# A change to a kernel

A Trainium2 kernel in Tile. Each change is traced through the code before it is run; then its result is given, and at the end why.

## The inputs

From the reference program:

~~~python
D_MODEL = 1024
BATCH = 1
SEQ = 2048
DEPTH = 2
CHUNK = 64
N_META = 16
EPS = 1e-6
N_EVEN = (DEPTH + 1) // 2
N_ODD = DEPTH // 2
CONV_W = 4
LRU_WIDTH = D_MODEL
LRU_BLOCKS = 4
LRU_BLOCK = LRU_WIDTH // LRU_BLOCKS
RG_LRU_C = 8.0
SSD_WIDTH = D_MODEL
SSD_HEAD_DIM = 64
SSD_HEADS = SSD_WIDTH // SSD_HEAD_DIM
SSD_GROUPS = 2
SSD_HPG = SSD_HEADS // SSD_GROUPS
SSD_STATE = 128
SSD_CHUNK = CHUNK
SSD_CONV_DIM = SSD_WIDTH + 2 * SSD_GROUPS * SSD_STATE
EVEN_SPLITS = (LRU_WIDTH, 2 * LRU_WIDTH, 2 * LRU_WIDTH + SSD_WIDTH,
               2 * LRU_WIDTH + SSD_WIDTH + SSD_CONV_DIM)
EVEN_IN = 2 * LRU_WIDTH + SSD_WIDTH + SSD_CONV_DIM + SSD_HEADS
EVEN_MIX = LRU_WIDTH + SSD_WIDTH
SB_HEADS = 16
SB_HEAD_DIM = D_MODEL // SB_HEADS
SB_WIDTH = SB_HEADS * SB_HEAD_DIM
SB_BLOCK = 128
ODD_IN = 4 * SB_WIDTH
kernel_name = 'hybrid_rglru_ssd_stickbreaking_meta'
~~~

The reference program's inputs, by name, type and shape:

~~~text
x: float32 [1, 2048, 1024]
meta: float32 [16, 1024]
even_norm: float32 [1, 1024]
even_w_in: float32 [1, 1024, 4624]
lru_conv_w: float32 [1, 4, 1024]
lru_conv_b: float32 [1, 1024]
lru_w_a: float32 [1, 4, 256, 256]
lru_b_a: float32 [1, 1024]
lru_w_x: float32 [1, 4, 256, 256]
lru_b_x: float32 [1, 1024]
lru_lambda: float32 [1, 1024]
ssd_conv_w: float32 [1, 4, 1536]
ssd_conv_b: float32 [1, 1536]
ssd_dt_bias: float32 [1, 16]
ssd_a_log: float32 [1, 16]
ssd_d: float32 [1, 16]
ssd_norm: float32 [1, 1024]
even_w_out: float32 [1, 2048, 1024]
odd_norm: float32 [1, 1024]
odd_w_in: float32 [1, 1024, 4096]
odd_w_out: float32 [1, 1024, 1024]
final_norm: float32 [1024]
~~~

## The kernel

This version passes the check below. Parts that the changes do not touch are left out, as marked.

~~~python
from contextlib import ExitStack
import concourse.bass as bass
import concourse.tile as tile
from concourse import mybir
from concourse.masks import make_identity
from concourse._compat import with_exitstack
F32 = mybir.dt.float32
F32R = mybir.dt.float32r
F16 = mybir.dt.float16
I32 = mybir.dt.int32
AF = mybir.ActivationFunctionType
ALU = mybir.AluOpType
AX = mybir.AxisListType
PSUM = bass.MemoryType.PSUM
DRAM = bass.MemoryType.DRAM
P = 128
D = 1024
KT = 8
NM = 16
SEQ = 2048
L = NM + SEQ
EPS = 1e-6
HEADS = 16
EXP_MASK = 0x7F800000
TILES = [(0, NM)] + [(NM + P * i, P) for i in range(SEQ // P)]
NT = len(TILES)
# ... lines 27 to 29 left out
def trunk_kernel(ctx: ExitStack, tc: tile.TileContext, a: dict, out: bass.AP, stop=None):
    nc = tc.nc
    V, S, G, T = nc.vector, nc.scalar, nc.gpsimd, nc.tensor
    def pool(name, bufs=1, side="left", space=None, stack=None):
        kw = dict(name=name, bufs=bufs, reuse_waits="tile")
        if space is not None:
            kw["space"] = space
        if side == "right":
            kw["side"] = "right"
        return (stack or ctx).enter_context(tc.tile_pool(**kw))
    dram = pool("dram", space=DRAM)
    const = pool("const")
    slab = pool("slab")
    small = pool("small", bufs=3)
    x, meta = a["x"], a["meta"]
    w_in0 = a["even_w_in"][0]
# ... lines 46 to 48 left out
    ya_d = dram.tile([2, P, KT, L], F16, name="ya_d")
    xbc_d = dram.tile([P, 12, L], F32, name="xbc_d")
    z_d = dram.tile([L, D], F32, name="z_d")
    ac_d = dram.tile([HEADS, NT, P], F32, name="ac_d")
    h1_d = dram.tile([L, D], F32, name="h1_d")
    o_d = dram.tile([P, KT, SEQ], F32, name="o_d")
    ident = const.tile([P, P], F32, name="ident")
    make_identity(nc, ident)
    ones = const.tile([P, P], F32, name="ones")
    V.memset(ones, 1.0)
    tri = const.tile([P, P], F32, name="tri")
    G.affine_select(out=tri, in_=ones, pattern=[[1, P]], compare_op=ALU.is_ge,
                    fill=0.0, base=0, channel_multiplier=-1)
    nhalf = const.tile([P, 1], F32, name="nhalf")
    V.memset(nhalf, -0.5)
    uh = slab.tile([P, KT, L], F16, name="uh")
    ul = slab.tile([P, KT, L], F16, name="ul")
    def rows(t):
        t0, n = TILES[t]
        return meta if t == 0 else x[0, t0 - NM:t0 - NM + n, :]
    def pow2_floor(dst, src):
        V.tensor_scalar(out=dst, in0=src, scalar1=1e-30, scalar2=None, op0=ALU.max)
        V.tensor_scalar(out=dst.bitcast(I32), in0=dst.bitcast(I32), scalar1=EXP_MASK,
                        scalar2=None, op0=ALU.bitwise_and)
    def rstd_of(ss, n, width, k=1.0):
        r = small.tile([P, 1], F32, name="rstd")
        V.tensor_scalar(out=r[:n], in0=ss[:n], scalar1=1.0 / (width * k * k),
                        scalar2=EPS / (k * k), op0=ALU.mult, op1=ALU.add)
        G.tensor_tensor(out=r[:n], in0=r[:n], in1=nhalf[:n], op=ALU.pow)
        return r
    def scaled_gain(p, src, name):
        row = p.tile([P, D], F32, name=name)
        nc.sync.dma_start(out=row, in_=src.rearrange("(o n) -> o n", o=1).to_broadcast([P, D]))
        m = small.tile([P, 1], F32, name="gm")
        V.tensor_reduce(out=m, in_=row, op=ALU.max, axis=AX.X, apply_absolute_value=True)
        p2 = small.tile([P, 1], F32, name="gp")
        pow2_floor(p2, m)
        r = small.tile([P, 1], F32, name="gr")
        V.reciprocal(out=r, in_=p2)
        V.tensor_scalar(out=row, in0=row, scalar1=r, scalar2=512.0, op0=ALU.mult, op1=ALU.mult)
# ... lines 89 to 101 stand in the diff
            self.groups, self.raws, self.ready = groups, {}, {}
        def load(self, i):
            if i >= len(self.groups):
                return
            src = self.groups[i]
            n = src.shape[1]
            raw = self.wp.tile([P, KT, self.width], F32, name="wraw", bufs=2)
            nc.sync.dma_start(out=raw[:, :, :n], in_=src.rearrange("(k p) c -> p k c", p=P))
            self.raws[i] = raw, n
        def scale(self, i):
            if i >= len(self.groups):
                return
            raw, n = self.raws[i]
            m = small.tile([P, 1], F32, name="wm")
            V.tensor_reduce(out=m, in_=raw[:, :, :n], op=ALU.max, axis=AX.XY, apply_absolute_value=True)
            ps = self.ps.tile([P, 1], F32, name="wps", tag="misc")
            T.matmul(ps, ones, m, start=True, stop=True)
            p2 = small.tile([P, 1], F32, name="wp2")
            pow2_floor(p2, ps)
            s = small.tile([P, 1], F32, name="ws")
            V.reciprocal(out=s, in_=p2)
            V.tensor_scalar(out=s, in0=s, scalar1=16384.0, scalar2=None, op0=ALU.mult)
            c = small.tile([P, 1], F32, name="wc", bufs=4)
            V.tensor_scalar(out=c, in0=p2, scalar1=self.inv_u, scalar2=1.0 / 16384.0,
                            op0=ALU.mult, op1=ALU.mult)
            self.ready[i] = s, c
        def split(self, i):
            if i >= len(self.groups):
                return
            raw, n = self.raws.pop(i)
            s, c = self.ready[i]
            hi = self.wp.tile([P, KT, self.width], F16, name="whi", bufs=2)
            lo = self.wp.tile([P, KT, self.width], F16, name="wlo", bufs=2)
            S.activation(out=hi[:, :, :n], in_=raw[:, :, :n], func=AF.Copy, scale=s)
            V.scalar_tensor_tensor(out=lo[:, :, :n], in0=raw[:, :, :n], scalar=s, in1=hi[:, :, :n],
                                   op0=ALU.mult, op1=ALU.subtract)
            self.ready[i] = hi, lo, c
        def take(self, i):
            return self.ready.pop(i)
    def mm3(ps, lhs, rhs, nk, start=True, stop=True):
        lh, ll = lhs
        rh, rl = rhs
        for k in range(nk):
            T.matmul(ps, lh(k), rh(k), start=start and k == 0, stop=False)
            T.matmul(ps, lh(k), rl(k), start=False, stop=False)
            T.matmul(ps, ll(k), rh(k), start=False, stop=stop and k == nk - 1)
    def softplus(p, xin, dst, n, rows_=P):
        shape = list(xin.shape)
        t = [p.tile([P] + shape[1:], F32, name=f"sp{n}{i}") for i in range(3)]
        e, s2, q = [v[:rows_] for v in t]
        V.scalar_tensor_tensor(out=e, in0=xin, scalar=-1.0, in1=xin, op0=ALU.mult, op1=ALU.max)
        S.activation(out=e, in_=e, func=AF.Exp, scale=-1.0)
        V.tensor_scalar(out=q, in0=e, scalar1=2.0, scalar2=None, op0=ALU.add)
        V.reciprocal(out=q, in_=q)
        V.tensor_tensor(out=e, in0=e, in1=q, op=ALU.mult)
        V.tensor_tensor(out=s2, in0=e, in1=e, op=ALU.mult)
        V.tensor_scalar(out=q, in0=s2, scalar1=1.0 / 17, scalar2=None, op0=ALU.mult)
        for d in (15, 13, 11, 9, 7, 5, 3):
            V.scalar_tensor_tensor(out=q, in0=q, scalar=1.0 / d, in1=s2, op0=ALU.add, op1=ALU.mult)
        V.scalar_tensor_tensor(out=q, in0=q, scalar=1.0, in1=e, op0=ALU.add, op1=ALU.mult)
        V.tensor_scalar(out=e, in0=xin, scalar1=0.0, scalar2=None, op0=ALU.max)
        V.scalar_tensor_tensor(out=dst, in0=q, scalar=2.0, in1=e, op0=ALU.mult, op1=ALU.add)
    prm = const.tile([P, KT, 9], F32, name="prm")
    scv = const.tile([P, 12, 5], F32, name="scv")
# ... lines 166 to 197 stand in the diff
            if src is not None:
                nc.sync.dma_start(out=pr[i:i + src.shape[0]], in_=src)
# ... lines 200 to 210 stand in the diff
        nl = p01.tile([P, KT], F32, name="nl")
        V.tensor_scalar(out=nl, in0=prm[:, :, 7], scalar1=-1.0, scalar2=None, op0=ALU.mult)
# ... lines 213 to 235 stand in the diff
            (lambda k: hi[:, k, h * P:(h + 1) * P], lambda k: lo[:, k, h * P:(h + 1) * P]),
            (lambda k: uh[:, k, c0:c0 + n], lambda k: ul[:, k, c0:c0 + n]), KT)
        return ps
    def conv_block(p, ps, c0, n, cvec, wv, bv, wlast, xprev, dst, defer):
        xin = p.tile([P, 3 + CW], F32, name="xin", bufs=3)
        S.activation(out=xin[:, 3:3 + n], in_=ps[:, :n], func=AF.Copy, scale=cvec)
        if xprev is None:
            V.memset(xin[:, 0:3], 0.0)
        else:
            px, pn = xprev
            V.tensor_copy(out=xin[:, 0:3], in_=px[:, pn:pn + 3])
        S.activation(out=dst[:, c0:c0 + n], in_=ps[:, :n], func=AF.Identity, scale=wlast, bias=bv)
        for j in range(3):
# ... lines 249 to 309 stand in the diff
            hi, lo, c = ready.pop(gi)
            lx = []
            for h in range(2):
                kt = 2 * j + h
                wl = small.tile([P, 1], F32, name="wl")
                V.tensor_scalar(out=wl, in0=prm[:, kt, 3:4], scalar1=c, scalar2=None, op0=ALU.mult)
                lxt = lr.tile([P, L], F32, name="lx", bufs=2)
                lx.append(lxt)
                xp = None
                for ci, (c0, n) in enumerate(CHUNKS):
                    ps = feature_chunk(hi, lo, h, c0, n)
                    xp = conv_block(lr, ps, c0, n, c, prm[:, kt, 0:3], prm[:, kt, 4:5], wl, xp, lxt, None)
                    if h == 0 and ci == 2:
                        prep_scale(gi + 1)
                        prep_split(gi + 1)
                        prep_load(gi + 2)
# ... lines 326 to 328 left out
            gi += 1
            hi, lo, c = ready.pop(gi)
            gw = []
            for nm in ("lru_w_a", "lru_w_x"):
                graw = lr.tile([P, 2, 256], F32, name="graw", bufs=1)
                nc.sync.dma_start(out=graw, in_=a[nm][0, j].rearrange("(k p) c -> p k c", p=P))
                gh = lr.tile([P, 2, 256], F32R, name="gh", bufs=2)
                gl = lr.tile([P, 2, 256], F32R, name="gl", bufs=2)
                S.activation(out=gh, in_=graw, func=AF.Copy)
                V.tensor_tensor(out=gl, in0=graw, in1=gh.bitcast(F32), op=ALU.subtract)
                gw.append((gh, gl))
            R = [lr.tile([P, L], F32, name="R", bufs=2) for _ in range(2)]
            I = [lr.tile([P, L], F32, name="I", bufs=2) for _ in range(2)]
            H = [lr.tile([P, L], F32, name="H", bufs=2) for _ in range(2)]
            for ci, (c0, n) in enumerate(CHUNKS):
                xh = lr.tile([P, 2, CW], F32R, name="xh", bufs=2)
                xl = lr.tile([P, 2, CW], F32R, name="xl", bufs=2)
                for h in range(2):
                    S.activation(out=xh[:, h, :n], in_=lx[h][:, c0:c0 + n], func=AF.Copy)
                    V.tensor_tensor(out=xl[:, h, :n], in0=lx[h][:, c0:c0 + n],
                                    in1=xh[:, h, :n].bitcast(F32), op=ALU.subtract)
                for h in range(2):
                    kt = 2 * j + h
                    for w, dst, bi in ((gw[0], R, 5), (gw[1], I, 6)):
                        ps = psA.tile([P, CW], F32, name="acc", bufs=5)
                        mm3(ps[:, :n],
                            (lambda k: w[0][:, k, h * P:(h + 1) * P], lambda k: w[1][:, k, h * P:(h + 1) * P]),
                            (lambda k: xh[:, k, :n], lambda k: xl[:, k, :n]), 2)
                        S.activation(out=dst[h][:, c0:c0 + n], in_=ps[:, :n], func=AF.Sigmoid,
                                     bias=prm[:, kt, bi:bi + 1])
                    V.tensor_tensor(out=I[h][:, c0:c0 + n], in0=I[h][:, c0:c0 + n],
                                    in1=lx[h][:, c0:c0 + n], op=ALU.mult)
            def chain(h, kt, R, I, H):
                q = lr.tile([P, L // 2], F32, name="q", bufs=1)
                yield
                S.activation(out=H[h], in_=R[h], func=AF.Tanh, scale=psp[:, kt:kt + 1])
                S.activation(out=R[h], in_=R[h], func=AF.Exp, scale=nsp[:, kt:kt + 1])
                yield
                for s in range(2):
                    sl_ = slice(s * L // 2, (s + 1) * L // 2)
                    S.activation(out=q, in_=R[h][:, sl_], func=AF.Square)
                    V.scalar_tensor_tensor(out=H[h][:, sl_], in0=q, scalar=1.0, in1=H[h][:, sl_],
                                           op0=ALU.add, op1=ALU.mult)
                    yield
                S.activation(out=H[h], in_=H[h], func=AF.Sqrt)
# ... lines 374 to 376 left out
                V.tensor_tensor_scan(out=H[h], data0=R[h], data1=I[h], initial=0.0,
                                     op0=ALU.mult, op1=ALU.add)
# ... lines 379 to 382 left out
            for h in range(2):
                kt = 2 * j + h
                for ci, (c0, n) in enumerate(CHUNKS):
                    ps = feature_chunk(hi, lo, h, c0, n)
                    sg = lr.tile([P, CW], F32, name="sg", bufs=2)
                    S.activation(out=sg[:, :n], in_=ps[:, :n], func=AF.Silu, scale=c)
                    V.tensor_tensor(out=H[h][:, c0:c0 + n], in0=H[h][:, c0:c0 + n], in1=sg[:, :n], op=ALU.mult)
                    if h == 0 and ci == 2:
                        prep_scale(gi + 1)
                        prep_split(gi + 1)
                        prep_load(gi + 2)
                m = small.tile([P, 1], F32, name="ym")
                V.tensor_reduce(out=m, in_=H[h], op=ALU.max, axis=AX.X, apply_absolute_value=True)
                p2 = small.tile([P, 1], F32, name="yp")
                pow2_floor(p2, m)
                s = small.tile([P, 1], F32, name="ysx")
                V.reciprocal(out=s, in_=p2)
                V.tensor_scalar(out=s, in0=s, scalar1=16384.0, scalar2=None, op0=ALU.mult)
                V.tensor_scalar(out=ysc[:, kt:kt + 1], in0=p2, scalar1=1.0 / 16384.0, scalar2=None, op0=ALU.mult)
                y16 = I[h].bitcast(F16)
                yh, yl = y16[:, 0:L], y16[:, L:2 * L]
                S.activation(out=yh, in_=H[h], func=AF.Copy, scale=s)
                V.scalar_tensor_tensor(out=yl, in0=H[h], scalar=s, in1=yh, op0=ALU.mult, op1=ALU.subtract)
                G.dma_start(out=ya_d[0, :, kt, :], in_=yh)
                G.dma_start(out=ya_d[1, :, kt, :], in_=yl)
# ... lines 408 to 413 stand in the diff
        for j in range(6):
            hi, lo, c = ready.pop(gi)
            for h in range(2):
                b = 2 * j + h
                wl = small.tile([P, 1], F32, name="wl")
                V.tensor_scalar(out=wl, in0=scv[:, b, 3:4], scalar1=c, scalar2=None, op0=ALU.mult)
                cv = xb.tile([P, L], F32, name="cv", bufs=2)
                xp = None
                for ci, (c0, n) in enumerate(CHUNKS):
                    ps = feature_chunk(hi, lo, h, c0, n)
                    xp = conv_block(xb, ps, c0, n, c, scv[:, b, 0:3], scv[:, b, 4:5], wl, xp, cv, None)
                    if h == 0 and ci == 2:
                        prep_scale(gi + 1)
                        prep_split(gi + 1)
                        prep_load(gi + 2)
                S.activation(out=cv, in_=cv, func=AF.Silu)
                G.dma_start(out=xbc_d[:, b, :], in_=cv)
            gi += 1
        woh = wo.tile([P, 16, D], F16, name="woh")
        wol = wo.tile([P, 16, D], F16, name="wol")
        wmx = small.tile([P, 16], F32, name="wmx")
        def wo_pass1(k):
            wr = xb.tile([P, D], F32, name="wr", bufs=3)
# ... lines 437 to 439 left out
        wst = const.tile([P, 16], F32, name="wst")
        woc = const.tile([P, 1], F32, name="woc")
        def wo_scale():
            m = small.tile([P, 1], F32, name="wm")
            V.tensor_reduce(out=m, in_=wmx, op=ALU.max, axis=AX.X)
            ps = psA.tile([P, 1], F32, name="wps", tag="misc")
            T.matmul(ps, ones, m, start=True, stop=True)
            p2 = small.tile([P, 1], F32, name="wp2")
            pow2_floor(p2, ps)
            s = small.tile([P, 1], F32, name="ws")
# ... lines 450 to 452 left out
        def wo_pass2(k):
            wr = xb.tile([P, D], F32, name="wr", bufs=3)
            nc.sync.dma_start(out=wr, in_=w_out0[k * P:(k + 1) * P, :])
            S.activation(out=woh[:, k, :], in_=wr, func=AF.Copy, scale=wst[:, k:k + 1])
            V.scalar_tensor_tensor(out=wol[:, k, :], in0=wr, scalar=wst[:, k:k + 1], in1=woh[:, k, :],
                                   op0=ALU.mult, op1=ALU.subtract)
        bg.extend([lambda k=k: wo_pass1(k) for k in range(16)])
        bg.append(wo_scale)
        bg.extend([lambda k=k: wo_pass2(k) for k in range(16)])
        for j in range(4):
            hi, lo, c = ready.pop(gi)
            for t in range(NT):
                t0, n = TILES[t]
                ps = psA.tile([P, CW], F32, name="acc", bufs=5)
                mm3(ps[:n, :256],
                    (lambda k: uh[:, k, t0:t0 + n], lambda k: ul[:, k, t0:t0 + n]),
                    (lambda k: hi[:, k, :], lambda k: lo[:, k, :]), KT)
                zt = xb.tile([P, 256], F32, name="zt", bufs=3)
                S.activation(out=zt[:n], in_=ps[:n, :256], func=AF.Silu, scale=c[:n])
                G.dma_start(out=z_d[t0:t0 + n, 256 * j:256 * j + 256], in_=zt[:n])
                if t == 8:
                    prep_scale(gi + 1)
                    prep_split(gi + 1)
                    prep_load(gi + 2)
                step(1)
            gi += 1
        while bg:
            step()
    sA.close()
    with ExitStack() as sb:
        pb = pool("pb", bufs=2, stack=sb)
        pb1 = pool("pb1", bufs=1, stack=sb)
        qb = pool("qb", bufs=1, space=PSUM, stack=sb)
        g1row, inv1 = scaled_gain(pb1, a["odd_norm"][0], "g1")
        stt = []
        for g in range(2):
# ... lines 489 to 495 stand in the diff
            return ap.rearrange("p (h d) -> p h d", d=64)
        B = {}
        def loads_a(t):
            t0, n = TILES[t]
            b = B[t] = {}
# ... lines 501 to 510 stand in the diff
            b = B[t]
            b["sz"] = pb.tile([P, D], F32, name="sz", bufs=1)
            nc.sync.dma_start(out=b["sz"][:n], in_=z_d[t0:t0 + n, :])
        def load_y(t):
            t0, n = TILES[t]
            b = B[t]
            b["ya"] = pb.tile([P, 2, KT, P], F16, name="ya", bufs=1)
            nc.sync.dma_start(out=b["ya"][:, 0, :, :n], in_=ya_d[0, :, :, t0:t0 + n])
            nc.sync.dma_start(out=b["ya"][:, 1, :, :n], in_=ya_d[1, :, :, t0:t0 + n])
        def load_h(t):
            t0, n = TILES[t]
            b = B[t]
            b["h"] = pb.tile([P, D], F32, name="h", bufs=1)
            nc.sync.dma_start(out=b["h"][:n], in_=rows(t))
        def s1(t):
            t0, n = TILES[t]
            b = B[t]
            xs = b["xs"]
            gps = qb.tile([P, 2, P], F32, name="gps", tag="gb")
            for g in range(2):
                T.matmul(gps[:n, g, :n], xs[:, 8 + g, :n], xs[:, 10 + g, :n], start=True, stop=True)
            gm = pb1.tile([P, 2, P], F32, name="gmk")
            V.tensor_tensor(out=gm[:n, :, :n], in0=gps[:n, :, :n],
                            in1=tri[:n, :n].unsqueeze(1).to_broadcast([n, 2, n]), op=ALU.mult)
            bps = qb.tile([P, 2, P], F32, name="bps", tag="gb")
            for g in range(2):
                T.transpose(bps[:n, g, :], xs[:, 8 + g, :n], ident)
            bt = b["bt"] = pb1.tile([P, 2, P], F32, name="bt")
            S.activation(out=bt[:n], in_=bps[:n], func=AF.Copy)
            X = b["X"] = pb1.tile([P, D], F32, name="X")
            for k0 in (0, 4):
                xps = qb.tile([P, 512], F32, name="tr", bufs=2)
                for k in range(4):
                    T.transpose(xps[:n, k * P:(k + 1) * P], xs[:, k0 + k, :n], ident)
                S.activation(out=X[:n, k0 * P:k0 * P + 512], in_=xps[:n], func=AF.Copy)
            xd = b["xd"] = pb1.tile([P, D], F32, name="xd")
            xe = b["xe"] = pb1.tile([P, D], F32, name="xe")
# ... lines 548 to 562 stand in the diff
            b = B[t]
            gs = slice(512 * g, 512 * g + 512)
            hs = slice(8 * g, 8 * g + 8)
            st = stt[g]
            yo = qb.tile([P, 512], F32, name="sac", bufs=3)
# ... lines 568 to 574 stand in the diff
            y = b["y"][:n, gs]
            G.tensor_tensor(out=v3(st), in0=v3(st), in1=bc(ela[:, t, hs], P, 8), op=ALU.mult)
            V.tensor_tensor(out=v3(y), in0=v3(yo[:n]), in1=bc(eac[:, t, hs], n, 8), op=ALU.mult)
            V.tensor_tensor(out=y, in0=y, in1=yd[:n], op=ALU.add)
            V.tensor_tensor(out=st, in0=st, in1=dsp, op=ALU.add)
# ... lines 580 to 594 stand in the diff
            if part == 0:
                b["ops"] = [qb.tile([P, 512], F32, name="ops%d" % h) for h in range(2)]
            y = b["ya"] if part == 0 else b["yb"]
            for h in range(2):
                hs = slice(512 * h, 512 * h + 512)
                mm3(b["ops"][h][:n],
                    (lambda k: y[:, 0, k, :n], lambda k: y[:, 1, k, :n]),
                    (lambda k: woh[:, 8 * part + k, hs], lambda k: wol[:, 8 * part + k, hs]),
                    KT, start=part == 0, stop=part == 1)
        def o_done(t):
            t0, n = TILES[t]
            b = B[t]
            h1 = b["h"]
            for h in range(2):
                hs = slice(512 * h, 512 * h + 512)
# ... lines 610 to 628 stand in the diff
                loads_a(t + 1)
            if 0 <= t - 1 < NT:
                o_part(t - 1, 0)
# ... lines 632 to 639 stand in the diff
            if t < NT:
                s2(t, 1)
                if t + 1 < NT:
                    load_z(t + 1)
            if 0 <= t - 1 < NT:
                o_done(t - 1)
            if t < NT:
                s3(t)
    sB.close()
    if stop == "B":
        for nm, t in (("ya", ya_d), ("xbc", xbc_d), ("z", z_d), ("h1", h1_d), ("ac", ac_d)):
            if "dbg_" + nm in a:
                nc.sync.dma_start(out=a["dbg_" + nm], in_=t)
        nc.sync.dma_start(out=a["dbg_uh"], in_=uh)
        nc.sync.dma_start(out=a["dbg_ul"], in_=ul)
        return
    with ExitStack() as sc:
        wp1 = pool("wp1", stack=sc)
        pc = pool("pc", stack=sc)
        qc = pool("qc", space=PSUM, stack=sc)
        onehot = pc.tile([P, 528], F32, name="onehot")
        V.memset(onehot[:, 0:400], 0.0)
        V.tensor_copy(out=onehot[:, 400:528], in_=ident)
# ... lines 663 to 665 left out
            def tile(self, shape, dt, name=None, tag=None):
                return qc.tile(shape, dt, name=name, tag="acc")
        groups = []
        for p in range(8):
            for i in (1, 2, 0, 3):
                groups.append(w_in1[:, D * i + P * p:D * i + P * p + P])
        prep = WPrep(wp1, PSWrap(), inv1, P, groups)
# ... lines 673 to 675 left out
        def split_ps(ps, shape, hname, lname, bufs=2):
            h = pc.tile([P] + shape, F16, name=hname, bufs=bufs)
            l = pc.tile([P] + shape, F16, name=lname, bufs=bufs)
            S.activation(out=h, in_=ps, func=AF.Copy, scale=DN)
            V.scalar_tensor_tensor(out=l, in0=ps, scalar=DN, in1=h, op0=ALU.mult, op1=ALU.subtract)
            return h, l
        def proj(p):
            yield lambda: p < 2 or done[p - 2] == 4
            d = pairs[p] = {"q": {}, "g": {}}
            gi = 4 * p
            if p == 0:
                prep.load(0)
                prep.load(1)
                prep.scale(0)
                prep.split(0)
            def ahead(i, stage):
                if stage == 0:
                    prep.load(i + 1)
                elif stage == 1:
                    prep.scale(i)
                else:
                    prep.split(i)
            d["k"] = kk = pc.tile([P, 2, L], F16, name="kk", bufs=2)
            def fchunk(hi, lo, c0, n, res):
                ps = qc.tile([P, 512], F32, name="acc")
                res.append(ps)
                for k0 in range(0, KT, 2):
                    mm3(ps[:, :n], (lambda k: hi[:, k0 + k, :], lambda k: lo[:, k0 + k, :]),
                        (lambda k: uh[:, k0 + k, c0:c0 + n], lambda k: ul[:, k0 + k, c0:c0 + n]), 2,
                        start=k0 == 0, stop=k0 == KT - 2)
                    yield
            hi, lo, ck = prep.take(gi)
            for ci, (c0, n) in enumerate(CHUNKS):
                res = []
                yield from fchunk(hi, lo, c0, n, res)
# ... lines 711 to 715 left out
                if ci < 3:
                    ahead(gi + 1, ci)
                yield
            hi, lo, cv = prep.take(gi + 1)
            d["v"] = vv = pc.tile([P, 2, NT, P], F16, name="vv", bufs=2)
# ... lines 721 to 723 left out
            for gix, tg in enumerate(([0], [1, 2, 3, 4], [5, 6, 7, 8], [9, 10, 11, 12], [13, 14, 15, 16])):
                ps = qc.tile([P, 4, P], F32, name="acc")
                for ti, t in enumerate(tg):
                    t0, n = TILES[t]
                    mm3(ps[:n, ti, :],
                        (lambda k: uh[:, k, t0:t0 + n], lambda k: ul[:, k, t0:t0 + n]),
                        (lambda k: hi[:, k, :], lambda k: lo[:, k, :]), KT)
                    yield
                vh, vl = vv[:n, 0, tg[0]:tg[-1] + 1, :], vv[:n, 1, tg[0]:tg[-1] + 1, :]
                S.activation(out=vh, in_=ps[:n, :len(tg), :], func=AF.Copy, scale=DN)
                V.scalar_tensor_tensor(out=vl, in0=ps[:n, :len(tg), :], scalar=DN, in1=vh,
                                       op0=ALU.mult, op1=ALU.subtract)
                if gix < 3:
                    ahead(gi + 2, gix)
                yield
            hi, lo, cq = prep.take(gi + 2)
# ... lines 740 to 744 left out
            for ci in range(4):
                c0 = NM + 512 * ci
                yield lambda: done[p - 1] >= ci
                res = []
                yield from fchunk(hi, lo, c0, 512, res)
                h = pc.tile([P, 512], F16, name="sth", bufs=2)
                qt = pc.tile([P, 3, 512], F16, name="qt", bufs=5)
                S.activation(out=h, in_=res[0], func=AF.Copy, scale=DN)
# ... lines 753 to 762 left out
            hi, lo, cg = prep.take(gi + 3)
# ... lines 764 to 775 left out
        def attn(p):
# ... lines 777 to 783 left out
            def zstep(u, hd, j, store):
                i, k0, w, diag = u
# ... lines 786 to 822 left out
            def tstep(u, sub, store):
                i, k0, w, diag = u
                off, kn, vt, jmin = sub
                r = []
                for hd in range(2):
                    tp = qc.tile([P, 512], F32, name="tp", bufs=2)
                    for j in range(jmin, 4):
                        T.transpose(tp[:kn, P * j:P * j + P], store[hd, j][:, off:off + kn], ident)
                    hi = pc.tile([P, 512], F16, name="hi", bufs=4)
                    lo = pc.tile([P, 512], F16, name="lo", bufs=4)
# ... lines 833 to 846 left out
            def subs_of(u):
                i, k0, w, diag = u
# ... lines 849 to 859 left out
            for ui, u in enumerate(units):
                i, k0, w, diag = u
# ... lines 862 to 913 left out
    with ExitStack() as se:
# ... lines 915 to 926 left out
        def d_load(t):
            ot = pe.tile([P, KT, P], F32, name="ot")
            nc.sync.dma_start(out=ot, in_=o_d[:, :, P * t:P * t + P])
            h1 = pe.tile([P, D], F32, name="hd")
# ... lines 931 to 937 left out
        for t in range(SEQ // P):
            h1, oh, ol = nxt
# ... lines 940 to 951 left out
            jk = pe.tile([P, D], F16, name="jke")
            ss = small.tile([P, 1], F32, name="sse")
# ... lines 954 to 980 left out
~~~

## The check

Each version is built for the chip and then run in the instruction-level simulator with its race detector on. The run must end, and the outputs must be finite and agree with the reference within bounds. A version can fail by a data race, a semaphore race, a deadlock, NaN or inf, wrong values, a read of memory that it has not written, or a refusal by the build. The simulator fills memory that was never written with NaN and refuses most reads of bytes that still belong to an earlier tile. Tile gives a tile its slot at its first write; tiles of one tag take their slots in the order in which the code first writes them, while other ready work may be reordered; a deadlock over slots is found when the kernel is built.

## Change 1, to the kernel above

~~~diff
--- before.py
+++ after.py
@@ -89,13 +89,6 @@
         inv = const.tile([P, 1], F32, name=name + "_inv")
         V.tensor_scalar(out=inv, in0=p2, scalar1=1.0 / 512.0, scalar2=None, op0=ALU.mult)
         return row, inv
-    def split_transposed(src, n, hi, lo, k0, c0, ps_pool, tag="tr"):
-        tr = ps_pool.tile([P, 4, P], F32, name=tag, bufs=2)
-        for k in range(4):
-            T.transpose(tr[:, k, :n], src[:n, k * P:(k + 1) * P], ident[:n, :n])
-        S.activation(out=hi[:, k0:k0 + 4, c0:c0 + n], in_=tr[:, :, :n], func=AF.Copy)
-        V.tensor_tensor(out=lo[:, k0:k0 + 4, c0:c0 + n], in0=tr[:, :, :n],
-                        in1=hi[:, k0:k0 + 4, c0:c0 + n], op=ALU.subtract)
     class WPrep:
         def __init__(self, wp, ps_pool, inv_u, width, groups):
             self.wp, self.ps, self.inv_u, self.width = wp, ps_pool, inv_u, width
@@ -166,32 +159,50 @@
     nsp = const.tile([P, KT], F32, name="nsp")
     psp = const.tile([P, KT], F32, name="psp")
     ysc = const.tile([P, 2 * KT], F32, name="ysc")
-    da = const.tile([P, NT, HEADS], F32, name="da")
-    dtt = const.tile([P, NT, HEADS], F32, name="dtt")
-    act = const.tile([P, NT, HEADS], F32, name="act")
-    eac = const.tile([P, NT, HEADS], F32, name="eac")
-    ela = const.tile([P, NT, HEADS], F32, name="ela")
-    dst_ = const.tile([P, NT, HEADS], F32, name="dst_")
-    dsk = const.tile([P, HEADS], F32, name="dsk")
+    def norm_transpose(p, src, n, t0, grow):
+        ss = small.tile([P, 1], F32, name="ss")
+        sh = p.tile([P, D], F16, name="sh")
+        S.activation(out=sh[:n], in_=src[:n], func=AF.Square, accum_out=ss[:n])
+        r = rstd_of(ss, n, D)
+        V.scalar_tensor_tensor(out=src[:n], in0=src[:n], scalar=r[:n], in1=grow[:n],
+                               op0=ALU.mult, op1=ALU.mult)
+        split_dma(p, sh, src, n, uh[:, :, t0:t0 + n], ul[:, :, t0:t0 + n])
+    def split_dma(p, sh, src, n, hi, lo):
+        sl = p.tile([P, D], F16, name="sl")
+        S.activation(out=sh[:n], in_=src[:n], func=AF.Copy)
+        V.tensor_tensor(out=sl[:n], in0=src[:n], in1=sh[:n], op=ALU.subtract)
+        nc.sync.dma_start_transpose(out=hi, in_=sh[:n])
+        nc.sync.dma_start_transpose(out=lo, in_=sl[:n])
+    groups = []
+    for j in range(4):
+        groups.append(w_in0[:, 256 * j:256 * j + 256])
+        groups.append(w_in0[:, 1024 + 256 * j:1280 + 256 * j])
+    groups.append(w_in0[:, 4608:4624])
+    for j in range(6):
+        groups.append(w_in0[:, 3072 + 256 * j:3328 + 256 * j])
+    for j in range(4):
+        groups.append(w_in0[:, 2048 + 256 * j:2304 + 256 * j])
     sA = ctx.enter_context(ExitStack())
     wp = pool("wp", stack=sA)
+    psA = pool("psA", bufs=1, space=PSUM, stack=sA)
     with ExitStack() as s0:
         p0 = pool("p0", bufs=3, side="right", stack=s0)
         p01 = pool("p01", bufs=1, side="right", stack=s0)
-        q0 = pool("q0", bufs=2, space=PSUM, stack=s0)
         g0row, inv0 = scaled_gain(p01, a["even_norm"][0], "g0")
+        prep = WPrep(wp, psA, inv0, 256, groups)
+        prep_load, prep_scale, prep_split = prep.load, prep.scale, prep.split
+        ready = prep.ready
         for t in range(NT):
             t0, n = TILES[t]
-            xt = p0.tile([P, D], F32, name="xt")
+            xt = p0.tile([P, D], F32, name="xt", bufs=4)
             nc.sync.dma_start(out=xt[:n], in_=rows(t))
-            jk = p0.tile([P, D], F32, name="jk", bufs=2)
-            ss = small.tile([P, 1], F32, name="ss")
-            S.activation(out=jk[:n], in_=xt[:n], func=AF.Square, accum_out=ss[:n])
-            r = rstd_of(ss, n, D)
-            V.scalar_tensor_tensor(out=xt[:n], in0=xt[:n], scalar=r[:n], in1=g0row[:n],
-                                   op0=ALU.mult, op1=ALU.mult)
-            for k0 in (0, 4):
-                split_transposed(xt[:, k0 * P:(k0 + 4) * P], n, uh, ul, k0, t0, q0, tag="tr")
+            if t == 1:
+                prep_load(0)
+            if t == 3:
+                prep_scale(0)
+                prep_split(0)
+            norm_transpose(p0, xt, n, t0, g0row)
+        prep_load(1)
         pr = p01.tile([9, D], F32, name="pr")
         for i, src in enumerate((a["lru_conv_w"][0], None, None, None, a["lru_conv_b"], a["lru_b_a"],
                                  a["lru_b_x"], a["lru_lambda"], a["ssd_norm"])):
@@ -200,11 +211,11 @@
         pq = p01.tile([5, 1536], F32, name="pq")
         nc.sync.dma_start(out=pq[0:4], in_=a["ssd_conv_w"][0])
         nc.sync.dma_start(out=pq[4:5], in_=a["ssd_conv_b"])
-        tp = q0.tile([P, KT, 9], F32, name="tp", tag="prm", bufs=1)
+        tp = psA.tile([P, KT, 9], F32, name="tp", tag="misc")
         for k in range(KT):
             T.transpose(tp[:, k, :], pr[:, k * P:(k + 1) * P], ident[:9, :9])
         V.tensor_copy(out=prm, in_=tp)
-        tq = q0.tile([P, 12, 5], F32, name="tq", tag="prm", bufs=1)
+        tq = psA.tile([P, 12, 5], F32, name="tq", tag="misc")
         for k in range(12):
             T.transpose(tq[:, k, :], pq[:, k * P:(k + 1) * P], ident[:5, :5])
         V.tensor_copy(out=scv, in_=tq)
@@ -213,23 +224,11 @@
         softplus(p01, nl, psp, "a")
         V.tensor_scalar(out=nsp, in0=psp, scalar1=-8.0, scalar2=None, op0=ALU.mult)
         V.tensor_scalar(out=psp, in0=psp, scalar1=8.0, scalar2=None, op0=ALU.mult)
-    psA = pool("psA", bufs=1, space=PSUM, stack=sA)
     bg = []
     def step(n=1):
         for _ in range(n):
             if bg:
                 bg.pop(0)()
-    groups = [w_in0[:, 4608:4624]]
-    for j in range(4):
-        groups.append(w_in0[:, 256 * j:256 * j + 256])
-        groups.append(w_in0[:, 1024 + 256 * j:1280 + 256 * j])
-    for j in range(6):
-        groups.append(w_in0[:, 3072 + 256 * j:3328 + 256 * j])
-    for j in range(4):
-        groups.append(w_in0[:, 2048 + 256 * j:2304 + 256 * j])
-    prep = WPrep(wp, psA, inv0, 256, groups)
-    prep_load, prep_scale, prep_split = prep.load, prep.scale, prep.split
-    ready = prep.ready
     def feature_chunk(hi, lo, h, c0, n):
         ps = psA.tile([P, CW], F32, name="acc", bufs=5)
         mm3(ps[:, :n],
@@ -249,61 +248,7 @@
             V.scalar_tensor_tensor(out=dst[:, c0:c0 + n], in0=xin[:, j:j + n], scalar=wv[:, j:j + 1],
                                    in1=dst[:, c0:c0 + n], op0=ALU.mult, op1=ALU.add)
         return xin, n
-    prep_load(0)
-    prep_load(1)
-    prep_scale(0)
-    prep_split(0)
-    prep_scale(1)
-    prep_split(1)
-    prep_load(2)
-    hi, lo, c = ready.pop(0)
-    dps = psA.tile([P, NT, HEADS], F32, name="dps", tag="misc")
-    for t in range(NT):
-        t0, n = TILES[t]
-        mm3(dps[:n, t, :],
-            (lambda k: uh[:, k, t0:t0 + n], lambda k: ul[:, k, t0:t0 + n]),
-            (lambda k: hi[:, k, :HEADS], lambda k: lo[:, k, :HEADS]), KT)
-    with ExitStack() as sd:
-        pd = pool("pd", side="right", stack=sd)
-        db = pd.tile([P, HEADS], F32, name="db")
-        al = pd.tile([P, HEADS], F32, name="al")
-        for dst, nm in ((db, "ssd_dt_bias"), (al, "ssd_a_log"), (dsk, "ssd_d")):
-            nc.sync.dma_start(out=dst, in_=a[nm].to_broadcast([P, HEADS]))
-        S.activation(out=al, in_=al, func=AF.Exp)
-        V.tensor_scalar(out=al, in0=al, scalar1=-1.0, scalar2=None, op0=ALU.mult)
-        V.memset(dtt[:, 0, :], 0.0)
-        V.memset(da[:, 0, :], 0.0)
-        for r0, ts_ in ((NM, slice(0, 1)), (P, slice(1, NT))):
-            nn = ts_.stop - ts_.start
-            xx = pd.tile([P, nn, HEADS], F32, name="xx%d" % nn)[:r0]
-            V.scalar_tensor_tensor(out=xx, in0=dps[:r0, ts_, :], scalar=c[:r0],
-                                   in1=db[:r0].unsqueeze(1).to_broadcast([r0, nn, HEADS]),
-                                   op0=ALU.mult, op1=ALU.add)
-            softplus(pd, xx, dtt[:r0, ts_, :], "b%d" % nn, r0)
-            V.tensor_tensor(out=da[:r0, ts_, :], in0=dtt[:r0, ts_, :],
-                            in1=al[:r0].unsqueeze(1).to_broadcast([r0, nn, HEADS]), op=ALU.mult)
-        daf = da.rearrange("p t h -> p (t h)")
-        cps = psA.tile([P, NT * HEADS], F32, name="cps", tag="misc")
-        T.matmul(cps, tri, daf, start=True, stop=True)
-        lps = psA.tile([P, NT * HEADS], F32, name="lps", tag="misc")
-        T.matmul(lps, ones, daf, start=True, stop=True)
-        actf = act.rearrange("p t h -> p (t h)")
-        V.tensor_copy(out=actf, in_=cps)
-        S.activation(out=eac.rearrange("p t h -> p (t h)"), in_=actf, func=AF.Exp)
-        S.activation(out=ela.rearrange("p t h -> p (t h)"), in_=lps, func=AF.Exp)
-        dsf = dst_.rearrange("p t h -> p (t h)")
-        V.tensor_tensor(out=dsf, in0=lps, in1=actf, op=ALU.subtract)
-        S.activation(out=dsf, in_=dsf, func=AF.Exp)
-        V.tensor_tensor(out=dsf, in0=dsf, in1=dtt.rearrange("p t h -> p (t h)"), op=ALU.mult)
-        for q in range(0, NT, 4):
-            m = min(4, NT - q)
-            aps = psA.tile([HEADS, 4, P], F32, name="aps", tag="misc")
-            for i in range(m):
-                T.matmul(aps[:, i, :], da[:, q + i, :], tri, start=True, stop=True)
-            asb = pd.tile([HEADS, 4, P], F32, name="asb")
-            S.activation(out=asb[:, :m, :], in_=aps[:, :m, :], func=AF.Copy)
-            G.dma_start(out=ac_d[:, q:q + m, :], in_=asb[:, :m, :])
-    gi = 1
+    gi = 0
     with ExitStack() as sl:
         lr = pool("lr", bufs=1, side="right", stack=sl)
         for j in range(4):
@@ -408,6 +353,65 @@
             gi += 1
     V.tensor_scalar(out=ysc[:, KT:], in0=prm[:, :, 8], scalar1=1.0 / 1024.0, scalar2=None, op0=ALU.mult)
     sB = ctx.enter_context(ExitStack())
+    dtp = pool("dtp", side="right", stack=sB)
+    da = dtp.tile([P, NT, HEADS], F32, name="da")
+    dtt = dtp.tile([P, NT, HEADS], F32, name="dtt")
+    act = dtp.tile([P, NT, HEADS], F32, name="act")
+    eac = dtp.tile([P, NT, HEADS], F32, name="eac")
+    ela = dtp.tile([P, NT, HEADS], F32, name="ela")
+    dst_ = dtp.tile([P, NT, HEADS], F32, name="dst_")
+    dsk = dtp.tile([P, HEADS], F32, name="dsk")
+    hi, lo, c = ready.pop(gi)
+    prep_scale(gi + 1)
+    prep_split(gi + 1)
+    prep_load(gi + 2)
+    gi += 1
+    dps = psA.tile([P, NT, HEADS], F32, name="dps", tag="misc")
+    for t in range(NT):
+        t0, n = TILES[t]
+        mm3(dps[:n, t, :],
+            (lambda k: uh[:, k, t0:t0 + n], lambda k: ul[:, k, t0:t0 + n]),
+            (lambda k: hi[:, k, :HEADS], lambda k: lo[:, k, :HEADS]), KT)
+    with ExitStack() as sd:
+        pd = pool("pd", side="right", stack=sd)
+        db = pd.tile([P, HEADS], F32, name="db")
+        al = pd.tile([P, HEADS], F32, name="al")
+        for dst, nm in ((db, "ssd_dt_bias"), (al, "ssd_a_log"), (dsk, "ssd_d")):
+            nc.sync.dma_start(out=dst, in_=a[nm].to_broadcast([P, HEADS]))
+        S.activation(out=al, in_=al, func=AF.Exp)
+        V.tensor_scalar(out=al, in0=al, scalar1=-1.0, scalar2=None, op0=ALU.mult)
+        V.memset(dtt[:, 0, :], 0.0)
+        V.memset(da[:, 0, :], 0.0)
+        for r0, ts_ in ((NM, slice(0, 1)), (P, slice(1, NT))):
+            nn = ts_.stop - ts_.start
+            xx = pd.tile([P, nn, HEADS], F32, name="xx%d" % nn)[:r0]
+            V.scalar_tensor_tensor(out=xx, in0=dps[:r0, ts_, :], scalar=c[:r0],
+                                   in1=db[:r0].unsqueeze(1).to_broadcast([r0, nn, HEADS]),
+                                   op0=ALU.mult, op1=ALU.add)
+            softplus(pd, xx, dtt[:r0, ts_, :], "b%d" % nn, r0)
+            V.tensor_tensor(out=da[:r0, ts_, :], in0=dtt[:r0, ts_, :],
+                            in1=al[:r0].unsqueeze(1).to_broadcast([r0, nn, HEADS]), op=ALU.mult)
+        daf = da.rearrange("p t h -> p (t h)")
+        cps = psA.tile([P, NT * HEADS], F32, name="cps", tag="misc")
+        T.matmul(cps, tri, daf, start=True, stop=True)
+        lps = psA.tile([P, NT * HEADS], F32, name="lps", tag="misc")
+        T.matmul(lps, ones, daf, start=True, stop=True)
+        actf = act.rearrange("p t h -> p (t h)")
+        V.tensor_copy(out=actf, in_=cps)
+        S.activation(out=eac.rearrange("p t h -> p (t h)"), in_=actf, func=AF.Exp)
+        S.activation(out=ela.rearrange("p t h -> p (t h)"), in_=lps, func=AF.Exp)
+        dsf = dst_.rearrange("p t h -> p (t h)")
+        V.tensor_tensor(out=dsf, in0=lps, in1=actf, op=ALU.subtract)
+        S.activation(out=dsf, in_=dsf, func=AF.Exp)
+        V.tensor_tensor(out=dsf, in0=dsf, in1=dtt.rearrange("p t h -> p (t h)"), op=ALU.mult)
+        for q in range(0, NT, 4):
+            m = min(4, NT - q)
+            aps = psA.tile([HEADS, 4, P], F32, name="aps", tag="misc")
+            for i in range(m):
+                T.matmul(aps[:, i, :], da[:, q + i, :], tri, start=True, stop=True)
+            asb = pd.tile([HEADS, 4, P], F32, name="asb")
+            S.activation(out=asb[:, :m, :], in_=aps[:, :m, :], func=AF.Copy)
+            G.dma_start(out=ac_d[:, q:q + m, :], in_=asb[:, :m, :])
     wo = pool("wo", side="right", stack=sB)
     with ExitStack() as sx:
         xb = pool("xb", bufs=1, stack=sx)
@@ -489,7 +493,6 @@
             st = pb1.tile([P, 512], F32, name="st%d" % g)
             V.memset(st, 0.0)
             stt.append(st)
-        jk = pb1.tile([P, D], F16, name="jkb")
         def bc(ap, n, m):
             return ap[:n].unsqueeze(2).to_broadcast([n, m, 64])
         def v3(ap):
@@ -501,10 +504,10 @@
             b["xs"] = pb.tile([P, 12, P], F32, name="xs", bufs=2)
             nc.sync.dma_start(out=b["xs"][:, :, :n], in_=xbc_d[:, :, t0:t0 + n])
             b["acr"] = []
-            for g in range(2):
-                acr = pb.tile([P, 8, P], F32, name="acr", bufs=3)
+            for g in range(4):
+                acr = pb.tile([P, 4, P], F32, name="acr", bufs=5)
                 nc.sync.dma_start(out=acr[:n, :, :n],
-                                  in_=ac_d[8 * g:8 * g + 8, t, :n].unsqueeze(0).to_broadcast([n, 8, n]))
+                                  in_=ac_d[4 * g:4 * g + 4, t, :n].unsqueeze(0).to_broadcast([n, 4, n]))
                 b["acr"].append(acr)
         def load_z(t):
             t0, n = TILES[t]
@@ -548,15 +551,15 @@
             G.tensor_tensor(out=v3(xd[:n]), in0=v3(X[:n]), in1=bc(dtt[:, t, :], n, HEADS), op=ALU.mult)
             G.tensor_tensor(out=v3(xe[:n]), in0=v3(X[:n]), in1=bc(dst_[:, t, :], n, HEADS), op=ALU.mult)
             G.tensor_tensor(out=v3(X[:n]), in0=v3(X[:n]), in1=bc(dsk, n, HEADS), op=ALU.mult)
-            for g in range(2):
+            for g in range(4):
                 acr = b["acr"][g]
-                for e in range(8):
-                    hh = 8 * g + e
+                for e in range(4):
+                    hh = 4 * g + e
                     V.tensor_scalar(out=acr[:n, e, :n], in0=acr[:n, e, :n], scalar1=act[:n, t, hh:hh + 1],
                                     scalar2=0.0, op0=ALU.subtract, op1=ALU.min)
                 S.activation(out=acr[:n, :, :n], in_=acr[:n, :, :n], func=AF.Exp)
                 V.tensor_tensor(out=acr[:n, :, :n], in0=acr[:n, :, :n],
-                                in1=gm[:n, g, :n].unsqueeze(1).to_broadcast([n, 8, n]), op=ALU.mult)
+                                in1=gm[:n, g // 2, :n].unsqueeze(1).to_broadcast([n, 4, n]), op=ALU.mult)
             b["y"] = pb1.tile([P, D], F32, name="y")
         def s2(t, g):
             t0, n = TILES[t]
@@ -568,7 +571,7 @@
             T.matmul(yo[:n], b["xs"][:, 10 + g, :n], st, start=True, stop=True)
             yd = qb.tile([P, 512], F32, name="sac", bufs=3)
             for e in range(8):
-                T.matmul(yd[:n, 64 * e:64 * e + 64], b["acr"][g][:n, e, :n],
+                T.matmul(yd[:n, 64 * e:64 * e + 64], b["acr"][2 * g + e // 4][:n, e % 4, :n],
                          b["xd"][:n, 512 * g + 64 * e:512 * g + 64 * e + 64], start=True, stop=True)
             dsp = qb.tile([P, 512], F32, name="sac", bufs=3)
             T.matmul(dsp, b["bt"][:n, g, :], b["xe"][:n, gs], start=True, stop=True)
@@ -580,15 +583,14 @@
             V.tensor_tensor(out=y, in0=y, in1=b["X"][:n, gs], op=ALU.add)
             V.tensor_tensor(out=y, in0=y, in1=b["sz"][:n, gs], op=ALU.mult)
             ss = small.tile([P, 1], F32, name="ssb")
-            S.activation(out=jk[:n, gs], in_=y, func=AF.Square, accum_out=ss[:n])
+            S.activation(out=b["xd"][:n, gs], in_=y, func=AF.Square, accum_out=ss[:n])
             r = rstd_of(ss, n, 512, 1024.0)
             S.activation(out=y, in_=y, func=AF.Copy, scale=r[:n])
         def s3(t):
             t0, n = TILES[t]
             b = B[t]
             b["yb"] = pb1.tile([P, 2, KT, P], F16, name="yb")
-            for k0 in (0, 4):
-                split_transposed(b["y"][:, k0 * P:k0 * P + 512], n, b["yb"][:, 0], b["yb"][:, 1], k0, 0, qb)
+            split_dma(pb1, pb1.tile([P, D], F16, name="sh"), b["y"], n, b["yb"][:, 0, :, :n], b["yb"][:, 1, :, :n])
         def o_part(t, part):
             t0, n = TILES[t]
             b = B[t]
@@ -610,19 +612,11 @@
                 V.scalar_tensor_tensor(out=h1[:n, hs], in0=b["ops"][h][:n], scalar=woc[:n], in1=h1[:n, hs],
                                        op0=ALU.mult, op1=ALU.add)
             nc.sync.dma_start(out=h1_d[t0:t0 + n, :], in_=h1[:n])
-            ss = small.tile([P, 1], F32, name="ssu")
-            S.activation(out=jk[:n], in_=h1[:n], func=AF.Square, accum_out=ss[:n])
-            r = rstd_of(ss, n, D)
-            V.scalar_tensor_tensor(out=h1[:n], in0=h1[:n], scalar=r[:n], in1=g1row[:n],
-                                   op0=ALU.mult, op1=ALU.mult)
-        def u_part(t):
-            t0, n = TILES[t]
-            for k0 in (0, 4):
-                split_transposed(B[t]["h"][:, k0 * P:k0 * P + 512], n, uh, ul, k0, t0, qb)
+            norm_transpose(pb1, h1, n, t0, g1row)
             del B[t]
         loads_a(0)
         load_z(0)
-        for t in range(NT + 2):
+        for t in range(NT + 1):
             if t < NT:
                 s1(t)
             if t + 1 < NT:
@@ -632,8 +626,6 @@
             if t < NT:
                 load_y(t)
                 s2(t, 0)
-            if 0 <= t - 2:
-                u_part(t - 2)
             if 0 <= t - 1 < NT:
                 load_h(t - 1)
                 o_part(t - 1, 1)
~~~

### Trace

1. Hunks in order.
 - `split_transposed` goes; it used PSUM tag `tr`.
 - `da` to `dsk` leave `const`. `norm_transpose` and `split_dma` (F16 `sh`, `sl`, two `dma_start_transpose`) arrive. `groups` is reordered, with dt at index 8. `psA` opens early, `q0` goes, and `prep` is built in phase 0 with load, scale and split of group 0.
 - `tp` and `tq` move to `psA` tag `misc`.
 - The old group list and the dt block go, and `gi = 0`.
 - The dt block returns after the LRU loop, in pool `dtp` on the right, under `sB`.
 - `jkb` goes. `acr` becomes four tiles of [P,4,P] with 5 slots. `s1` and `s2` indices follow. The Square scratch becomes `b["xd"]`.
 - `s3` and `o_done` use DMA transposes; `u_part` and one loop trip go.

2. Are the transposes legal? `nc.sync.dma_start_transpose(out=hi, in_=sh[:n])` is issued from SP, which is HWDGE. The Trainium skill (DMA Transpose) asks for a 2-byte dtype, an SBUF destination, partitions a multiple of 16, and 32-byte alignment. F16 fits, and n is 16 or 128. Destination starts are t0*2 = 0, 32, 288, ..., 32+256*15 = 3872, all multiples of 32. The k step in `uh` is 2064*2 = 4128 = 129*32 bytes. In `yb` the steps are 256 and 2048 bytes. Source row element 128k+p must land at `[p, k, :]`, the layout the old per-k transposes gave; the [n,1024] to [P,8,n] shapes agree in element order.

3. Can two transposing streams overlap? Every added transpose is on `nc.sync`, so they form one stream, and Tile orders transposes of different streams anyway. No remote write is printed.

4. Who writes `sh` and `sl` before the DMA? ScalarE writes `sh[:n]` with Square, then Copy overwrites the same rows; VectorE writes `sl[:n]` from `src` minus `sh`. The DMA reads exactly `[:n]`. For t=0 that is 16 rows, all written. The Square junk is F16, but `accum_out` is the F32 `ss`; `jkb` had the same form. Inputs of ordinary size do not square past the F16 range, and the junk is overwritten in any case.

5. Group numbering. Phase 0 does load(0) at t=1, scale and split(0) at t=3, load(1) after the loop.
 - LRU j=0: pop(0); at h=0, ci=2 come scale(1), split(1), load(2). Then pop(1), scale(2), split(2), load(3).
 - A middle trip, j=2, pops 4 and 5 and prepares 5 and 6.
 - j=3 pops 6 and 7 and prepares 7 and 8, with loads 8 and 9.
 - The dt block pops 8, does scale(9), split(9), load(10), and sets gi=9.
 - Conv pops 9 to 14 and z pops 15 to 18; index 19 returns early.
 Group 8 is `w_in0[:, 4608:4624]`, n=16, matching `:HEADS`. Every pop finds hi, lo and c.

6. Slots of the weights. `whi` has 2: split(9) takes the slot of 7, whose last matmul is in the earlier j=3 loop, while 8 stays held for `dps`. `wraw` has 2: load(10) takes the slot of 8, read by split(8) before. `wc` has 4, so c of group 8 survives scale(9). No slot waits on later work.

7. PSUM in phase A: `acc` 5 banks and `misc` 1. The order in `misc` through the dt block is wps(0), tp, tq, wps(1), ..., wps(9), dps, cps, lps, aps. Is `dps` held while wps(9) wants the bank? wps(9) comes first in code and is read by `pow2_floor`. `dps` is last read by the `xx` lines before `cps`. `dps` takes 17*16*4 = 1088 bytes, within a bank. Phase B keeps gb 1, tr 2, sac 3, ops 2 = 8 banks.

8. Lifetime of `dtp`. It opens on the right after `lr` closes; `pd` opens above it and closes before `wo`. `da`, `dtt`, `act`, `eac`, `ela`, `dst_` and `dsk` have readers only in the dt block and phase B, and `sB.close()` follows the phase B loop. `ac_d` is written by G in the dt block and read in `loads_a`, later than the block, as a tracked DRAM tile. `sA.close()` frees only `wp` and `psA`. Nesting holds on each side.

9. Space. Could phase B grow past the limit? `acr` was 3*4096 = 12288 and is 5*2048 = 10240 bytes, so -2048. `jkb` gives -2048; `sh` and `sl` give +4096. Net 0. The dt tiles, 6*1088+64 = 6592 bytes, move from `const` to `dtp`: unchanged in the conv, z and B phases, and less during LRU. Phase 0 holds `wp` 32 KiB, slab 64.5 KiB, `p0` 16+6+6 KiB and a small `p01`, far below 208 KiB.

10. Indices of `acr`. Tile g holds heads 4g to 4g+3. `gm[:n, g // 2]` gives group 0 for heads 0-7 and 1 for 8-15. In `s2`, g=1, e=5 reads tile 2+1=3, row 1, which is head 13 = 8+5. The last, e=7, is tile 3, row 3, head 15.

11. Do five `acr` slots deadlock? Tile t=0 takes 0-3. Tile 1 takes 4, 0, 1, 2; its last load needs `s2(0,1)` to finish with tile 2. In code order that load stands before `load_y(0)`. At a middle t, `s2(t,1)` needs `xs`, `acr` and `sz` of t, all loaded in trip t-1. PE has `o_part(t-1,1)` ahead, which needs `yb` of t-1 (transposes of trip t-1) and the `ops` banks, freed by `o_done(t-2)`, whose `h` came in trip t-1. `load_h(t-1)` feeds only `o_done(t-1)`, after `s2(t,1)`. `load_y(t)` feeds `o_part(t,0)` in the next trip. Nothing behind the blocked load is needed to unblock it. At t=NT there are no loads_a.

12. Is `xd` clobbered early? `s2(t,0)` writes columns 0:512 after its `yd` matmuls read them; `s2(t,1)` reads 512:1024. `xe` is separate. The next `xd` is first written in `s1(t+1)`, after Square of `s2(t,1)`.

13. Single-slot `sh`, `sl`, `h`, `yb` in `pb1` and `pb`. Trip t: `o_done(t-1)` uses `sh` and `sl` and issues its transposes, then `s3(t)` takes the slots. `yb(t)` follows `o_part(t-1,1)`. `h1` is stored by DMA before the in-place scaling, a WAR that Tile orders. `del B[t-1]` precedes no later use, and `range(NT + 1)` ends with `o_done(16)`, so all 17 column ranges of `uh` and `ul` are rewritten before phase C.

14. Weighing: the riskiest new access is the set of DMA transposes writing `uh`, `ul` and `yb`; dtype, multiple-of-16 rows, 32-byte starts and the single `nc.sync` stream close it. The second, the `acr` ring, is closed by the position of `load_h(t-1)` after which only `o_done(t-1)` depends. The forecast is a pass, with residual doubt about the builder's handling of the 3-D transpose output.

Verdict before the run: it passes the check (chance of passing: 80 in 100).

### Result

The version passed the check.

## Why change 1 passed

A near version deadlocked:

~~~text
DeadlockException: Deadlock detected!
Tile h_9345 (needed by I-9346, InstDMACopy from kernel.py::527) is waiting for a slot of tag 'h' (without tag= or offset=, a tile's tag is its name) of pool 'pb' (bufs=1); all of that tag's slots are held by h_9105.
Tile sh_9186 (needed by I-9187, InstActivation from kernel.py::165) is waiting for a slot of tag 'sh' (without tag= or offset=, a tile's tag is its name) of pool 'pb1' (bufs=1); all of that tag's slots are held by sh_9099.
Tile sz_9420 (needed by I-9421, InstDMACopy from kernel.py::516) is waiting for a slot of tag 'sz' (without tag= or offset=, a tile's tag is its name) of pool 'pb' (bufs=1); all of that tag's slots are held by sz_9180.
[cut]
~~~

From that version to this one:

~~~diff
--- before.py
+++ after.py
@@ -584,7 +584,5 @@
             V.tensor_tensor(out=y, in0=y, in1=b["sz"][:n, gs], op=ALU.mult)
             ss = small.tile([P, 1], F32, name="ssb")
-            if g == 0:
-                b["sh"] = pb1.tile([P, D], F16, name="sh")
-            S.activation(out=b["sh"][:n, gs], in_=y, func=AF.Square, accum_out=ss[:n])
+            S.activation(out=b["xd"][:n, gs], in_=y, func=AF.Square, accum_out=ss[:n])
             r = rstd_of(ss, n, 512, 1024.0)
             S.activation(out=y, in_=y, func=AF.Copy, scale=r[:n])
@@ -593,5 +591,5 @@
             b = B[t]
             b["yb"] = pb1.tile([P, 2, KT, P], F16, name="yb")
-            split_dma(pb1, b["sh"], b["y"], n, b["yb"][:, 0, :, :n], b["yb"][:, 1, :, :n])
+            split_dma(pb1, pb1.tile([P, D], F16, name="sh"), b["y"], n, b["yb"][:, 0, :, :n], b["yb"][:, 1, :, :n])
         def o_part(t, part):
             t0, n = TILES[t]
~~~

The tightest place is tag `sh` of pool `pb1`, which has one slot. In a trip the order is `s2(t, 0)`, `s2(t, 1)`, `o_done(t - 1)`, `s3(t)`. `o_done` calls `norm_transpose(pb1, h1, ...)`, which takes a `sh`. `s3(t)` takes another.

Here the Square in `s2` writes `b["xd"][:n, gs]`, columns that the `yd` matmuls of the same g have already read. The `sh` of `s3` is first written by the Copy in `split_dma`, after `o_done(t - 1)`. The two uses therefore follow each other, each ending with its transpose.

The near version created `b["sh"]` at `g == 0`, and the Square wrote it there. The slot then stayed held until `split_dma` in `s3(t)`, with `o_done(t - 1)` in between. That `split_dma` cannot run first: its `sl`, also of a one-slot tag, comes in code order after the `sl` of `o_done(t - 1)`, which is computed from the `sh` that waits. This fits the message: `sh_9186`, needed by an InstActivation, waits while `sh_9099` holds the slot. Line 165 is the Square in `norm_transpose`, so `sh_9186` is the tile of `o_done(t - 1)`, and the holder `sh_9099`, numbered before `h_9105` of `load_h(t - 1)`, fits the early tile of `s2(t, 0)`. The waits on `h` and `sz` are likely consequences: `h_9105` awaits `o_done`, and the next trip's `s2` cannot free `sz_9180`.

The deciding rule, a slot taken at first write in code order within a tag, comes from the check's text. The message shows `bufs=1` and the holder.

The trace in hindsight. Step 13 decided it: "`o_done(t-1)` uses `sh` and `sl` and issues its transposes, then `s3(t)` takes the slots". Step 12 supplies the other half, that `xd` is free as scratch. Step 14 ranks the transposes and the `acr` ring as the main risks; the near version broke on `sh`. Step 2 rests on the builder accepting the 3-D transpose output; the pass settles it for the checker. Its effect on a chip is not run.

To carry over. When a helper that takes a one-slot tag is called from two stages of a software-pipelined loop, list each tile's first write and last read in code order, and check that no tile spans the other stage's first write.
